# A change to a kernel

A Trainium2 kernel in Tile. Each change is traced through the code before it is run; then its result is given, and at the end why.

## The inputs

From the reference program:

~~~python
D_MODEL = 1024
BATCH = 1
SEQ = 256
DEPTH = 1
CONV_DIM = D_MODEL
CONV_WIDTH = 31
GMLP_DIM = D_MODEL
GMLP_HEADS = 8
GMLP_HEAD_DIM = GMLP_DIM // GMLP_HEADS
CHUNK = 128
N_EXPERTS = 32
TOP_K = 4
D_EXPERT = D_MODEL
SWIGLU_ALPHA = 1.702
SWIGLU_LIMIT = 7.0
MOE_BLOCK = 256
LN_EPS = 1e-5
DEEPNORM_ALPHA = (2.0 * DEPTH) ** 0.25
DEEPNORM_BETA = (8.0 * DEPTH) ** -0.25
N_MOD = 6
IN_WIDTHS = (CONV_DIM, CONV_DIM, GMLP_DIM, GMLP_DIM, D_MODEL, D_MODEL)
IN_DIM = sum(IN_WIDTHS)
IN_SPLITS = tuple(int(s) for s in np.cumsum(IN_WIDTHS)[:-1])
kernel_name = "conformer_gmlp_moe_deepnorm_block"
_first_inputs = setup_inputs
_narrow_inputs = setup_inputs
~~~

The reference program's inputs, by name, type and shape:

~~~text
x: float32 [1, 256, 1024]
c: float32 [1, 1024]
w_ada: float32 [1, 1024, 6144]
b_ada: float32 [1, 6144]
w_in: float32 [1, 1024, 6144]
b_in: float32 [1, 6144]
conv_w: float32 [1, 31, 1024]
conv_b: float32 [1, 1024]
ln_a_g: float32 [1, 1024]
ln_a_b: float32 [1, 1024]
w_pa: float32 [1, 1024, 1024]
b_pa: float32 [1, 1024]
ln_v_g: float32 [1, 1024]
ln_v_b: float32 [1, 1024]
w_s: float32 [1, 8, 128, 128]
b_s: float32 [1, 8, 128]
w_pb: float32 [1, 1024, 1024]
b_pb: float32 [1, 1024]
w_out: float32 [1, 1024, 1024]
b_out: float32 [1, 1024]
post1_g: float32 [1, 1024]
post1_b: float32 [1, 1024]
w_router: float32 [1, 1024, 32]
b_router: float32 [1, 32]
w_up: float32 [1, 32, 1024, 2048]
b_up: float32 [1, 32, 2048]
w_down: float32 [1, 32, 1024, 1024]
b_down: float32 [1, 32, 1024]
post2_g: float32 [1, 1024]
post2_b: float32 [1, 1024]
~~~

## The kernel

This version passes the check below. Parts that the changes do not touch are left out, as marked.

~~~python
from contextlib import ExitStack
import concourse.bass as bass
import concourse.tile as tile
from concourse import mybir
from concourse._compat import with_exitstack
F32 = mybir.dt.float32
F32R = mybir.dt.float32r
BF16 = mybir.dt.bfloat16
I32 = mybir.dt.int32
U32 = mybir.dt.uint32
AF = mybir.ActivationFunctionType
ALU = mybir.AluOpType
AX = mybir.AxisListType
ET = mybir.EngineType
PSUM = bass.MemoryType.PSUM
P = 128
D = 1024
T = 256
KC = D // P
NE = 32
# ... lines 21 to 26 left out
NRAW = 4
# ... lines 28 to 33 left out
def tile_decoder_block(ctx: ExitStack, tc: tile.TileContext,
                       x, c, w_ada, b_ada, w_in, b_in, conv_w, conv_b, ln_a_g, ln_a_b, w_pa, b_pa,
                       ln_v_g, ln_v_b, w_s, b_s, w_pb, b_pb, w_out, b_out, post1_g, post1_b,
                       w_router, b_router, w_up, b_up, w_down, b_down, post2_g, post2_b, out):
    nc = tc.nc
    V, S, G, PE = nc.vector, nc.scalar, nc.gpsimd, nc.tensor
    cst = ctx.enter_context(tc.tile_pool(name="cst", bufs=1))
    wp = ctx.enter_context(tc.tile_pool(name="wp", bufs=UNITS))
# ... lines 42 to 46 left out
    ctx.enter_context(tc.manual_schedule(engines={ET.PE, ET.SP}))
    in_order = tc.manual_schedule(engines={ET.Activation, ET.DVE, ET.Pool})
    in_order.__enter__()
    def dbg(name, ap):
        if DBG is not None:
            DBG(nc, name, ap)
    def unit(name, dtype=F32):
        return wp.tile([P, 2048], dtype, tag="w", name=name)
    def unit_kt(name, dtype=F32):
        return unit(name, dtype).rearrange("p (k t) -> p k t", k=KC)
    def unit_jd(name, dtype=F32):
        return unit(name, dtype).rearrange("p (j d) -> p j d", j=2)
    def kt(t):
        return t.rearrange("p (k t) -> p k t", k=KC)
    def jd(t):
        return t.rearrange("p (j d) -> p j d", j=2)
    def hilo(name):
        return [unit_kt(name + "h", F32R), unit_kt(name + "l", F32R)]
    def ztile(name):
        return psz.tile([P, 512], F32, tag="z", name=name)
    def ttile(name):
        return pst.tile([P, 512], F32, tag="t", name=name)
    def ytile(name):
        return psy.tile([P, 512], F32, tag="y", name=name)
    xt = unit_jd("xt")
    U_a, U_b = unit("U_a"), unit("U_b")
    U_c, U_d, U_e, U_f = unit("U_c"), unit("U_d"), unit("U_e"), unit("U_f")
    acc = unit_kt("acc")
    raws = [unit_kt(f"raw{i}") for i in range(NRAW)]
    hls = [hilo(f"hl{i}") for i in range(2)]
    hT = cT = hilo("hT")
    gT = mT = hilo("gT")
    xn, sgA, h2 = jd(U_a), kt(U_a), jd(U_a)
    sgB, h2T = kt(U_b), kt(U_b)
    vt, uT = jd(U_c), kt(U_d)
    scale2, shift2 = U_c[:, :D], U_d[:, :D]
    wT, bs = [U_e[:, i * D:(i + 1) * D].rearrange("p (h t) -> p h t", h=8) for i in range(2)]
    gate2, bdn = U_e[:, :D], U_e[:NE, D:]
    sg, sq = kt(U_f), kt(U_f)
    plan = [(w_ada, h * T) for h in range(8)]
    taken = [0, 0]
    start_raws = (raws + [acc] + [kt(u) for u in (U_b, U_c, U_d, U_e)])[:8]
    def raw_of(i):
        return start_raws[i] if i < 8 else raws[i % NRAW]
    released = set()
    def fetch():
        while taken[1] < len(plan):
            i = taken[1]
            last = i - NRAW if i >= 8 + NRAW else i % NRAW if i > 7 else None
            if last is not None and last not in released:
                return
            w, col0 = plan[i]
            nc.sync.dma_start(raw_of(i), w[0].rearrange("(k p) n -> p k n", p=P)[:, :, col0:col0 + T])
            taken[1] += 1
    def take(w, col0):
        i = taken[0]
        assert i < taken[1] and plan[i][1] == col0 and plan[i][0].tensor.name == w.tensor.name, (i, col0)
        taken[0] += 1
        return i
    def release(i):
        released.add(i)
        fetch()
    rows = pp1.tile([P, 4, P], F32, name="rows")
    V.memset(rows, 0.0)
    def row_load(dst0, src, i=0):
        n = src.shape[-1] // P
        nc.sync.dma_start(rows[dst0:dst0 + n, i, :], src.rearrange("o (r q) -> (o r) q", q=P))
    crow = pp1.tile([KC, P], F32, name="crow")
# ... lines 115 to 126 left out
    def bcast_row(src, name):
        t = pp1.tile([P, D], F32, tag="bc", name=name, bufs=3)
        nc.sync.dma_start(t, src.to_broadcast([P, D]))
        return t
    zp = pp1.tile([P, KC * (T + TAPS - 1)], F32, name="zp")
    ws_raw = zp[:, :D].rearrange("p (h s) -> p h s", h=8)
    zpv = zp.rearrange("p (k t) -> p k t", k=KC)
    yo = [zp[:, i * 512:(i + 1) * 512] for i in range(2)]
    rsw = zp[:, 1024:1024 + T]
    gate1 = pp1.tile([P, D], F32, name="gate1")
    ident = cst.tile([P, P], F32, name="ident")
    G.memset(ident, 0.0)
    G.affine_select(out=ident, in_=ident, compare_op=ALU.not_equal, fill=1.0, base=0,
                    pattern=[[-1, P]], channel_multiplier=1)
# ... lines 141 to 146 left out
    G.iota(iota, pattern=[[1, P]], base=0, channel_multiplier=0, allow_small_or_imprecise_dtypes=True)
    iotap = cst.tile([P, 1], F32, name="iotap")
    G.iota(iotap, pattern=[[0, 1]], base=0, channel_multiplier=1, allow_small_or_imprecise_dtypes=True)
    iotaq = cst.tile([P, 4], F32, name="iotaq")
    G.iota(iotaq, pattern=[[-1, 4]], base=0, channel_multiplier=1, allow_small_or_imprecise_dtypes=True)
    fg, bg, pg, late = [], [], [], []
    def run_late():
        while late:
            late.pop(0)()
    def work(n, p=0):
        for i in range(n):
            for q in (fg, bg, fg, pg):
                if q:
                    q.pop(0)()
        for _ in range(min(4 if p < 48 else 0, len(fg))):
            fg.pop(0)()
    def rsqrt_ops(y, v, t, scale=1.0):
        yi = y.bitcast(I32)
        ops = [lambda: V.tensor_scalar(v, v, scale, EPS, op0=ALU.mult, op1=ALU.add),
               lambda: V.tensor_scalar(yi, v.bitcast(I32), 1, None, op0=ALU.logical_shift_right),
               lambda: V.tensor_scalar(yi, yi, -1, 0x5F3759DF, op0=ALU.mult, op1=ALU.add)]
        for _ in range(3):
            if v.shape[-1] == 1:
                ops += [lambda: V.scalar_tensor_tensor(t, y, v, y, op0=ALU.mult, op1=ALU.mult)]
            else:
                ops += [lambda: V.tensor_tensor(t, y, y, ALU.mult), lambda: V.tensor_tensor(t, t, v, ALU.mult)]
            ops += [lambda: V.tensor_scalar(t, t, -0.5, 1.5, op0=ALU.mult, op1=ALU.add),
                    lambda: V.tensor_tensor(y, y, t, ALU.mult)]
# ... lines 175 to 181 left out
    def affine_ops(dst, src, g, b, name):
        ops, mu, rs = ln_ops(src, name)
        return ops + [lambda: V.scalar_tensor_tensor(dst, src, mu, g, op0=ALU.subtract, op1=ALU.mult),
                      lambda: V.scalar_tensor_tensor(dst, dst, rs, b, op0=ALU.mult, op1=ALU.add)]
# ... lines 186 to 197 left out
    def split_into(dst, k, full):
        S.activation(dst[0][:, k, :], full, AF.Copy)
        late.append(lambda: V.tensor_tensor(dst[1][:, k, :], full, dst[0][:, k, :], ALU.subtract))
    pr = cst.tile([P, 4, P], F32, name="pr")
    cond = cst.tile([P, KC], F32, name="cond")
    modc = cst.tile([P, 16], F32, name="modc")
    def mod_rows(h):
        unit_no = take(w_ada, h * T)
        w = raw_of(unit_no)
        ps = ytile(f"psmod{h}")
        for kk in range(2):
            for g in range(4):
                k = g * 2 + kk
                PE.matmul(ps[g * 32:(g + 1) * 32, :T], cond[:, k:k + 1].to_broadcast([P, 32]),
# ... lines 212 to 214 left out
        return r, lambda: S.activation(r, ps[:, :T], AF.Copy)
    def mod_col(h, r):
        tp = ttile(f"tpmod{h}")
        for q in range(2):
            PE.matmul(tp[:, q:q + 1], r[:, q * P:(q + 1) * P], gsel, start=True, stop=True)
        V.scalar_tensor_tensor(modc[:, h * 2:(h + 1) * 2], tp[:, 0:2], 1.0 if h >= 4 else 0.0,
# ... lines 221 to 230 left out
    def split_upto(n):
        while nsplit[0] <= min(n, len(parts) - 1):
# ... lines 233 to 240 left out
            S.activation(hl[0][:, :, cs], raw[:, :, cs], AF.Copy)
# ... lines 242 to 249 left out
    def mm3(ps, a, b):
        for k in range(KC):
            PE.matmul(ps, a[0][k], b[0][k], start=k == 0, stop=False)
            PE.matmul(ps, a[0][k], b[1][k], start=False, stop=False)
        for k in range(KC):
            PE.matmul(ps, a[1][k], b[0][k], start=False, stop=k == KC - 1)
    def ksl(a, lo, hi):
        return [a[:, k, lo:hi] for k in range(KC)]
# ... lines 258 to 276 left out
    def run_steps(steps):
        after = None
        for i, (p, f) in enumerate(steps):
            if p is not None:
# ... lines 281 to 283 left out
            ev = f()
            if after:
                after()
            after = ev
            if p is not None:
# ... lines 289 to 293 left out
    def conv_tap(w, k):
        i = w * KC + k
        return pr[:, 1 + i // 124, i % 124:i % 124 + 1]
    def tap(k, w):
        if w == 0:
            V.tensor_scalar(acc[:, k, :], zpv[:, k, 0:T], conv_tap(0, k), pr[:, 0, 48 + k:49 + k],
                            op0=ALU.mult, op1=ALU.add)
        else:
            V.scalar_tensor_tensor(acc[:, k, :], zpv[:, k, w:w + T], conv_tap(w, k), acc[:, k, :],
                                   op0=ALU.mult, op1=ALU.add)
    def pool_tap(k, w):
        if w == 0:
            S.activation(acc[:, k, :], zpv[:, k, 0:T], AF.Identity, scale=conv_tap(0, k), bias=pr[:, 0, 48 + k:49 + k])
        else:
            t = pp1.tile([P, T], F32, tag="ptap", name=f"pt{k}_{w}", bufs=3)
            S.activation(t, zpv[:, k, w:w + T], AF.Copy, scale=conv_tap(w, k))
            G.tensor_tensor(acc[:, k, :], acc[:, k, :], t, ALU.add)
    def emit_gate(ch, ps):
        S.activation(sg[:, ch, :], ps, AF.Sigmoid, bias=pr[:, 0, 8 + ch:9 + ch])
    def emit_val(ch, ps):
        V.scalar_tensor_tensor(zpv[:, ch, TAPS - 1:], ps, pr[:, 0, ch:ch + 1], sg[:, ch, :],
                               op0=ALU.add, op1=ALU.mult)
# ... lines 316 to 320 left out
    def emit_v(j, u, ps):
        V.tensor_tensor(vt[:, j, u * T:(u + 1) * T], ps, row_bc["bv"][:, u * T:(u + 1) * T], ALU.add)
        late.append(lambda: S.activation(vt[:, j, u * T:(u + 1) * T], vt[:, j, u * T:(u + 1) * T], AF.Gelu))
    def emit_u(ch, ps):
        S.activation(uT[:, ch, :], ps, AF.Gelu, bias=pr[:, 0, 16 + ch:17 + ch])
# ... lines 326 to 330 left out
        G.affine_select(out=ws_raw, in_=ws_raw, compare_op=ALU.is_ge, fill=0.0, base=0,
                        pattern=[[0, 8], [-1, P]], channel_multiplier=1)
    def ws_T(hh):
        tp = ttile(f"tpws{hh}")
        for q in range(4):
            transpose(tp[:, q * P:(q + 1) * P], ws_raw[:, hh * 4 + q, :])
        return lambda: S.activation(wT[:, hh * 4:(hh + 1) * 4, :], tp.rearrange("p (h t) -> p h t", h=4), AF.Copy)
    def mix(h):
        tp = ttile(f"tpmix{h}")
        for j in range(2):
            PE.matmul(tp[:, j * P:(j + 1) * P], vt[:, j, h * P:(h + 1) * P], wT[:, h, :], start=True, stop=True)
        def ev():
            gf = pp1.tile([P, T], F32, tag="chk", name=f"gf{h}", bufs=2)
            V.tensor_tensor(gf.rearrange("p (j t) -> p j t", j=2), tp[:, :T].rearrange("p (j t) -> p j t", j=2),
                            bs[:, h:h + 1, :].to_broadcast([P, 2, P]), ALU.add)
            V.tensor_tensor(gf, gf, uT[:, h, :], ALU.mult)
            split_into(gT, h, gf)
        return ev
    mods = [(dst[:, q * T:(q + 1) * T], 8 + i * 4 + q)
            for i, dst in enumerate((gate1, shift2, scale2, gate2)) for q in range(4)]
    pend = []
    def mod_a():
        dst, h = mods.pop(0)
        r, ev = mod_rows(h)
        pend.append((dst, h, r))
        return ev
    def mod_b():
        dst, h, r = pend.pop(0)
        ps = ytile(f"psbc{h}")
        PE.matmul(ps[:, :T], gsel.to_broadcast([P, P]), r, start=True, stop=False)
        for q in range(2):
            row = h * 2 + q
            PE.matmul(ps[:, q * P:(q + 1) * P], ident[:, row:row + 1].to_broadcast([P, P]), rows[:, 3, :],
                      start=False, stop=q == 1)
        return lambda: S.activation(dst, ps[:, :T], AF.Copy)
    def emit_sig(dst, col):
        return lambda ch, ps: S.activation(dst[:, ch, :], ps, AF.Sigmoid, bias=pr[:, 0, col + ch:col + ch + 1])
    def emit_pb(ch, ps):
        V.scalar_tensor_tensor(sgB[:, ch, :], ps, pr[:, 0, 80 + ch:81 + ch], sgB[:, ch, :], op0=ALU.add, op1=ALU.mult)
    def emit_pa(ch, ps):
        V.scalar_tensor_tensor(sgA[:, ch, :], ps, pr[:, 0, 72 + ch:73 + ch], sgA[:, ch, :], op0=ALU.add, op1=ALU.mult)
# ... lines 372 to 374 left out
    wr = cst.tile([P, KC, NE], F32, name="wr")
# ... lines 376 to 383 left out
    def loads_v():
        nc.sync.dma_start(br, b_router.to_broadcast([P, NE]))
        row_bc.update(bv=bcast_row(b_in[:, 3 * D:4 * D], "bv"), lvg=bcast_row(ln_v_g, "lvg"),
                      lvb=bcast_row(ln_v_b, "lvb"))
        nc.sync.dma_start(bs.rearrange("p h t -> p (h t)"), b_s.rearrange("o h t -> o (h t)").to_broadcast([P, D]))
# ... lines 389 to 391 left out
    def first_expert():
        V.tensor_scalar(tri, iota, iotap, None, op0=ALU.is_gt)
# ... lines 394 to 402 left out
        V.tensor_scalar(kbase[:, 0:1], gf0, iotap, 65536.0, op0=ALU.is_equal, op1=ALU.mult)
        V.tensor_tensor(kbase[:, 0:1], kbase[:, 0:1], iotap, ALU.subtract)
    ag = dense_cm(w_in, D, hT, emit_gate, "ag")
    av = dense_cm(w_in, 0, hT, emit_val, "av")
    vv = dense_tm(w_in, 3 * D, hT, emit_v, "v")
    uu = dense_cm(w_in, 2 * D, hT, emit_u, "u")
    gb = dense_cm(w_in, 5 * D, hT, emit_sig(sgB, 40), "gb")
    ga = dense_cm(w_in, 4 * D, hT, emit_sig(sgA, 32), "ga")
# ... lines 411 to 425 left out
    def chan_sum(src, name):
        ps = ytile(name)
# ... lines 428 to 431 left out
        return csum, lambda: S.activation(csum, ps[:, :T], AF.Copy, scale=-1.0 / D if src is acc else 1.0 / D)
    def to_rows(col, name):
        ps = ytile(name)
        for j in range(2):
            PE.matmul(ps[:, j * P:(j + 1) * P], col[:, j:j + 1].to_broadcast([P, P]), ident, start=True, stop=True)
# ... lines 437 to 441 left out
    def conv_mean1():
        sums["mean"], ev = chan_sum(acc, "psmu")
        return ev
    def conv_mean2():
        ps = ytile("psmub")
        PE.matmul(ps[:, :T], gsel.to_broadcast([P, P]), sums["mean"], start=True, stop=True)
        def ev():
            for k in range(KC):
                V.tensor_tensor(acc[:, k, :], acc[:, k, :], ps[:, :T], ALU.add)
                S.activation(sq[:, k, :], acc[:, k, :], AF.Square)
        return ev
    def conv_var0():
        sums["var"], ev = chan_sum(sq, "psvar")
        return ev
    def conv_var1():
        ps = ytile("psvarc")
        for j in range(2):
            PE.matmul(ps[:, j:j + 1], sums["var"][:, j * P:(j + 1) * P], gsel, start=True, stop=True)
        def ev():
            V.tensor_copy(cm[:, :, 0], ps[:, 0:2])
            run(rsqrt_ops(cm[:, :, 1], cm[:, :, 0], cm[:, :, 2]))
        return ev
    def conv_var2():
        ps = to_rows(cm[:, :, 1], "psvarb")
        def ev():
            S.activation(rsw, ps, AF.Copy)
            for k in range(KC):
                fg.append(lambda k=k: conv_a(k))
                if k:
                    fg.append(lambda k=k - 1: conv_b_(k))
            fg.append(lambda: conv_b_(KC - 1))
        return ev
    def conv_a(k):
        V.scalar_tensor_tensor(acc[:, k, :], acc[:, k, :], pr[:, 0, 56 + k:57 + k], rsw, op0=ALU.mult, op1=ALU.mult)
        S.activation(sq[:, k, :], acc[:, k, :], AF.Sigmoid, bias=pr[:, 0, 64 + k:65 + k])
    def conv_b_(k):
        V.scalar_tensor_tensor(acc[:, k, :], acc[:, k, :], pr[:, 0, 64 + k:65 + k], sq[:, k, :],
                               op0=ALU.add, op1=ALU.mult)
        split_into(cT, k, acc[:, k, :])
    def pre_pa():
        flush()
        bout = row_bc["bout"]
        V.tensor_tensor(bout, bout, gate1, ALU.mult)
        for j in range(2):
            fg.append(lambda j=j: V.scalar_tensor_tensor(xt[:, j, :], xt[:, j, :], ALPHA, bout,
                                                         op0=ALU.mult, op1=ALU.add))
# ... lines 488 to 496 left out
    def wo_step(j, n, u):
        if u == 0:
            wops[n] = ztile(f"wop{j}{n}")
        ps = wops[n]
        mm3(ps[:, u * T:(u + 1) * T], [ksl(a, j * P, (j + 1) * P) for a in mT],
            [ksl(a, 0, T) for a in hl_of(wo[n * 4 + u * 2])])
        def ev():
            cols = slice(n * 512, (n + 1) * 512)
            V.tensor_tensor(yo[n], ps, gate1[:, cols], ALU.mult)
            V.tensor_tensor(xt[:, j, cols], yo[n], xt[:, j, cols], ALU.add)
            if n == 0:
                wops["ln"] = affine_ops(xt[:, j, :], xt[:, j, :], row_bc["p1g"], row_bc["p1b"], f"lnp{j}")
            wops["ln"].pop(0)()
            if n:
                fg.extend(wops["ln"] + affine_ops(h2[:, j, :], xt[:, j, :], scale2, shift2, f"ln2{j}"))
        return ev if u else None
# ... lines 513 to 515 left out
    def lookahead(seq, i):
        lim = [q for q, _ in seq[i:] if q is not None][:3]
        return max(seq[i][0], min(lim[-1], seq[i][0] + (2 if seq[i][0] < 63 else 4)))
    upto, nmod = -1, 8
    for i, (p, f) in enumerate(seq):
        if f is mod_a:
            plan.append((w_ada, nmod * T))
            nmod += 1
        elif p is not None:
# ... lines 525 to 529 left out
    transpose(tpc[:, :KC], crow)
    S.activation(cond, tpc[:, :KC], AF.Sigmoid)
    V.tensor_tensor(cond, cond, tpc[:, :KC], ALU.mult)
    lnx = [ln_ops(xt[:, j, :], f"ln0{j}") for j in range(2)]
    both(lnx[0][0], lnx[1][0])
    for j in range(2):
        V.tensor_scalar(xn[:, j, :], xt[:, j, :], lnx[j][1], lnx[j][2], op0=ALU.subtract, op1=ALU.mult)
    rs_ = {}
    xps = []
    for h in range(9):
        if h < 8:
            rs_[h], ev = mod_rows(h)
            ev()
        if h == 1:
            tp = ttile("tp_rows")
            for i in range(4):
                transpose(tp[:, i * P:(i + 1) * P], rows[:, i, :])
            V.tensor_copy(pr.rearrange("p a b -> p (a b)"), tp)
            for kp in range(KC // 2):
# ... lines 549 to 556 left out
        if h > 4:
            for k in (2 * (h - 5), 2 * (h - 5) + 1):
                hf = pp1.tile([P, T], F32, tag="chk", name=f"hf{k}", bufs=2)
                V.tensor_scalar(hf, xps[k // 2][:, k % 2 * T:(k % 2 + 1) * T], modc[:, 8 + k:9 + k], modc[:, k:k + 1],
                                op0=ALU.mult, op1=ALU.add)
# ... lines 562 to 565 left out
    def reg(i, hi, engs):
        return nc.values_load(tabi[0:1, i:i + 1], min_val=0, max_val=hi, engines=engs)
    def load_expert(r):
        e = reg(r, NE - 1, [ET.SP]) if r else nc.values_load(e0i, min_val=0, max_val=NE - 1, engines=[ET.SP])
        kw = {} if r == 0 else dict(cond=nact_l > r - 1)
        tiles = []
        for h in range(2):
            for q in range(4):
                t = unit(f"u{r}{h}{q}").rearrange("p (k a n) -> p k a n", k=2, a=2)
                nc.sync.dma_start(t.rearrange("p k a n -> p (k a) n"), w_up[0][bass.ds(e, 1)].rearrange(
                    "o (p k) (a n) -> p (o k a) n", p=P, a=2)[:, q * 4:(q + 1) * 4, h * 512:(h + 1) * 512], **kw)
                tiles.append(t)
        for q in range(4):
            t = unit(f"d{r}{q}").rearrange("p (k n) -> p k n", k=2)
            nc.sync.dma_start(t, w_down[0][bass.ds(e, 1), q * T:(q + 1) * T, :].rearrange(
                "o (k p) n -> p (o k) n", p=P), **kw)
            tiles.append(t)
        return tiles
    run_steps(seq)
    flush()
    run_late()
    first = load_expert(0)
    dbg("x1", xt)
    dbg("h2", h2)
    p1.__exit__(None, None, None)
    wk = ctx.enter_context(tc.tile_pool(name="wk", bufs=1))
    zb = [ztile(f"zb{i}") for i in range(4)]
    tb = [ttile(f"tb{i}") for i in range(2)]
    yb = [ytile(f"yb{i}") for i in range(2)]
    xh, xl = hT
    aTh, aTl = gT
    (xmh, amh), (xml, aml) = [[t[:, :, i * P:(i + 1) * P] for i in range(2)] for t in gT]
    bup = wk.tile([P, 512], F32, name="bup")
    nc.gpsimd.dma_start(bup, b_up[0].rearrange("e (q n) -> (e q) n", n=512))
    nc.gpsimd.dma_start(bdn, b_down[0])
    stage = [[t.rearrange("p k t -> p (k t)")[:, i * D:(i + 1) * D] for t in hls[0]] for i in range(2)]
    def parts_ahead(srcs):
        def part(i):
            hi, lo = [t[:, i % 2 * 512:(i % 2 + 1) * 512] for t in stage[i // 2 % 2]]
            S.activation(hi, srcs[i], AF.Copy)
            V.tensor_tensor(lo, srcs[i], hi, ALU.subtract)
            return hi, lo
        done = [part(i) for i in range(3)]
        for i in range(len(srcs)):
            if i + 3 < len(srcs):
                done.append(part(i + 3))
            yield done[i]
    def up_parts(U):
        return parts_ahead([U[k // 2][:, k % 2, a, :] for k in range(KC) for a in range(2)])
    def down_parts(Dt):
        return parts_ahead([Dt[k // 2][:, k % 2, n * 512:(n + 1) * 512] for k in range(KC) for n in range(2)])
    early = up_parts(first[0:4])
    early_w = next(early)
    for j in range(2):
        js = slice(j * P, (j + 1) * P)
        for i, tp in enumerate((tb, yb)[j]):
            ks = slice(i * 4, i * 4 + 4)
            for k in range(4):
                transpose(tp[:, k * P:(k + 1) * P], h2[:, j, i * 4 + k:D:KC])
            v = tp.rearrange("p (k t) -> p k t", k=4)
            S.activation(h2T[:, ks, js], v, AF.Copy)
            S.activation(xh[:, ks, js], v, AF.Copy)
            V.tensor_tensor(xl[:, ks, js], v, xh[:, ks, js], ALU.subtract)
    logits = cst.tile([P, 2, NE], F32, name="logits")
    lgT = cst.tile([P, T], F32, name="lgT")
    m8 = cst.tile([P, 2, 8], F32, name="m8")
    i8 = cst.tile([P, 2, 8], U32, name="i8")
    i8f = cst.tile([P, 2, 4], F32, name="i8f")
    ew = cst.tile([P, 2, 4], F32, name="ew")
    es = cst.tile([P, 2, 2], F32, name="es")
    wd = cst.tile([P, 2, NE], F32, name="wd")
    oh = cst.tile([P, 4, NE], F32, name="oh")
    wdT = cst.tile([NE, T], F32, name="wdT")
    cnt = cst.tile([NE, 4], F32, name="cnt")
    mkT = cst.tile([NE, T], F32, name="mkT")
    cmp = cst.tile([NE, NE], F32, name="cmp")
    wR = cst.tile([P, 2, NE], F32, name="wR")
    trow = cst.tile([1, 4, NE], F32, name="trow")
    tabi = cst.tile([1, 40], I32, name="tabi")
    mR = cst.tile([P, 2, NE], BF16, name="mR")
    pos = cst.tile([P, 2, NE], F32, name="pos")
    sel = wk.tile([P, 4, NE], F32, name="sel")
    bupT = wk.tile([P, 16, NE], F32, name="bupT")
    def top_experts():
        for kk in range(2):
            for g in range(4):
                PE.matmul(tb[0][g * NE:(g + 1) * NE, :T], wr[:, g * 2 + kk, :], h2T[:, g * 2 + kk, :],
                          start=kk == 0, stop=kk == 1)
        S.activation(lgT, tb[0][:, :T], AF.Copy)
        for j in range(2):
            PE.matmul(tb[1][:, j * NE:(j + 1) * NE], lgT[:, j * P:(j + 1) * P], esel, start=True, stop=True)
        V.tensor_tensor(logits, tb[1][:, :2 * NE].rearrange("p (j e) -> p j e", j=2),
                        br[:, None, :].to_broadcast([P, 2, NE]), ALU.add)
        for j in range(2):
            V.max(m8[:, j, :], logits[:, j, :])
            V.max_index(i8[:, j, :], m8[:, j, :], logits[:, j, :])
            V.tensor_scalar(ew[:, j, :], m8[:, j, 0:4], m8[:, j, 0:1], None, op0=ALU.subtract)
        V.tensor_copy(i8f, i8[:, :, 0:4])
        S.activation(ew, ew, AF.Exp)
        V.tensor_reduce(es[:, :, 0], ew, axis=AX.X, op=ALU.add)
        V.reciprocal(es[:, :, 1], es[:, :, 0])
        V.tensor_tensor(ew, ew, es[:, :, 1:2].to_broadcast([P, 2, 4]), ALU.mult)
        for j in range(2):
            for q in range(4):
                V.tensor_scalar(oh[:, q, :], iota[:, :NE], i8f[:, j, q:q + 1], ew[:, j, q:q + 1],
                                op0=ALU.is_equal, op1=ALU.mult)
            V.tensor_tensor(oh[:, 0:2, :], oh[:, 0:2, :], oh[:, 2:4, :], ALU.add)
            V.tensor_tensor(wd[:, j, :], oh[:, 0, :], oh[:, 1, :], ALU.add)
    def counts():
        for j in range(2):
            transpose(yb[0][:NE, j * P:(j + 1) * P], wd[:, j, :])
    def counts_v():
        V.tensor_copy(wdT, yb[0][:NE, :T])
        V.tensor_scalar(mkT, wdT, 0.0, None, op0=ALU.is_gt)
        V.tensor_reduce(cnt[:, 0:1], mkT, axis=AX.X, op=ALU.add)
        V.scalar_tensor_tensor(cnt[:, 1:2], cnt[:, 0:1], 64.0, kbase[:NE, 0:1], op0=ALU.mult, op1=ALU.add)
    def ranks():
        PE.matmul(yb[1][:NE, :NE], cnt[:, 1:2].to_broadcast([NE, NE]), ident[:NE, :NE], start=True, stop=True)
    def ranks_v():
        V.tensor_scalar(cmp, yb[1][:NE, :NE], cnt[:, 1:2], None, op0=ALU.is_gt)
        V.tensor_reduce(cnt[:, 2:3], cmp, axis=AX.X, op=ALU.add)
        V.tensor_scalar(perm[:NE, :], iota[:NE, :NE], cnt[:, 2:3], None, op0=ALU.is_equal)
    def tables():
        PE.matmul(tb[0][0:1, :NE], cnt[:, 0:1], perm[:NE, :], start=True, stop=True)
        PE.matmul(tb[0][0:1, NE:2 * NE], iotap[:NE, :], perm[:NE, :], start=True, stop=True)
        for j in range(2):
            PE.matmul(tb[1][:, j * NE:(j + 1) * NE], wdT[:, j * P:(j + 1) * P], perm[:NE, :], start=True, stop=True)
        PE.matmul(yb[0][:, :NE], iotap[:NE, 0:1].to_broadcast([NE, P]), perm[:NE, :], start=True, stop=True)
    def tables_v():
        V.tensor_copy(trow[:, 0:2, :], tb[0][0:1, :2 * NE].rearrange("p (a e) -> p a e", a=2))
        V.tensor_copy(tabf[:, 0:NE], trow[:, 1, :])
        for q, lim in enumerate((0.0, 32.0, 64.0, 128.0)):
            V.tensor_scalar(trow[:, 2, 1:], trow[:, 0, 1:], lim, None, op0=ALU.is_gt)
            V.tensor_reduce(tabf[:, 32 + q:33 + q], trow[:, 2, 1:], axis=AX.X, op=ALU.add)
        V.tensor_copy(tabi, tabf)
    def weights_v():
        V.tensor_copy(wR, tb[1][:, :2 * NE].rearrange("p (j e) -> p j e", j=2))
        V.tensor_scalar(mR, wR, 0.0, None, op0=ALU.is_gt)
        for q in range(4):
            V.tensor_scalar(sel[:, q, :], yb[0][:, :NE], 4.0, iotaq[:, q:q + 1], op0=ALU.mult, op1=ALU.is_equal)
    def positions():
        pp = yb[1]
        PE.matmul(pp[:, 0:NE], tri, mR[:, 0, :], start=True, stop=True)
        PE.matmul(pp[:, NE:2 * NE], tri, mR[:, 1, :], start=True, stop=False)
        PE.matmul(pp[:, NE:2 * NE], onesb, mR[:, 0, :], start=False, stop=True)
    def positions_v():
        V.tensor_scalar(pos, wR, 0.0, 1000.0, op0=ALU.is_le, op1=ALU.mult)
        V.tensor_tensor(pos, pos, yb[1][:, :2 * NE].rearrange("p (j e) -> p j e", j=2), ALU.add)
    def up_biases(q):
        for b in range(4):
            cc = q * 4 + b
            PE.matmul(yb[0][:, cc * NE:(cc + 1) * NE], bup[:, b * P:(b + 1) * P], sel[:, q, :],
                      start=True, stop=True)
    def up_biases_v():
        V.tensor_copy(bupT.rearrange("p c r -> p (c r)"), yb[0])
    def down_biases():
        for n in range(2):
            for j in range(2):
                PE.matmul((tb, yb)[n][j], wdT[:, j * P:(j + 1) * P], bdn[:, n * 512:(n + 1) * 512], start=True, stop=True)
    def down_biases_v(n, j):
        cols = slice(n * 512, (n + 1) * 512)
        t = wk.tile([P, 512], F32, tag="gsl"[j], name=f"bd{j}{n}", bufs=1)
        V.tensor_tensor(t, (tb, yb)[n][j], gate2[:, cols], ALU.mult)
        V.scalar_tensor_tensor(yacc[:, j, cols], xt[:, j, cols], ALPHA, t, op0=ALU.mult, op1=ALU.add)
    yacc = xt
    gate2w = wk.tile([P, D], F32, name="gate2w")
    cengs = [ET.PE, ET.Activation, ET.DVE]
    def preload():
        t = cst.tile([P, 1], F32, tag="pre", name="pre", bufs=2)
        S.activation(t, gsel, AF.Sigmoid)
    def spread(ops, n):
        return [ops[i:i + n] for i in range(0, len(ops), n)]
    def large_up(banks, ahead, w, between):
        for i in range(2 * KC):
            k, a = i // 2, i % 2
            w = w or next(ahead)
            for c in range(4):
                o = banks[c][:, a * T:(a + 1) * T]
                ws = [t[:, c * P:(c + 1) * P] for t in w]
                PE.matmul(o, ws[0], xh[:, k, :], start=i == 0, stop=False)
                PE.matmul(o, ws[0], xl[:, k, :], start=False, stop=False)
                PE.matmul(o, ws[1], xh[:, k, :], start=False, stop=i == 2 * KC - 1)
            w = None
            run(between[i] if i < len(between) else [])
    def large_act(r, h, banks):
        nm = f"e{r}L{h}"
        ops = []
        for i in range(0, 4, 2):
            g, s, l = [wk.tile([P, 512], F32, tag=t, name=f"{nm}{t}{i}") for t in "gsl"]
            g2, l2 = [t.rearrange("p (c t) -> p c t", c=2) for t in (g, l)]
            cs = slice(h * 4 + i, h * 4 + i + 2)
            def lin(c, src, g2=g2, l2=l2):
# ... lines 758 to 762 left out
            ops += lin(i, banks[i]) + lin(i + 1, banks[i + 1]) + [
                lambda g=g, s=s: S.activation(s, g, AF.Sigmoid, scale=SWISH),
                lambda l=l: V.tensor_scalar(l, l, -LIMIT, 1.0, op0=ALU.max, op1=ALU.add),
                lambda g=g, s=s: V.tensor_tensor(g, g, s, ALU.mult),
                lambda g=g, l=l: V.tensor_tensor(g, l, g, ALU.mult),
                lambda g2=g2, cs=cs: S.activation(aTh[:, cs, :], g2, AF.Copy),
                lambda g2=g2, cs=cs: V.tensor_tensor(aTl[:, cs, :], g2, aTh[:, cs, :], ALU.subtract)]
        return ops
    def large_down(r, Dt, between):
        nm = f"e{r}Ly"
        for i, w in enumerate(down_parts(Dt)):
            k, n = i // 2, i % 2
            for j in range(2):
                js = slice(j * P, (j + 1) * P)
                o = zb[j * 2 + n]
                PE.matmul(o, aTh[:, k, js], w[0], start=k == 0, stop=False)
                PE.matmul(o, aTh[:, k, js], w[1], start=False, stop=False)
                PE.matmul(o, aTl[:, k, js], w[0], start=False, stop=k == KC - 1)
            run(between[i] if i < len(between) else [])
        for j in range(2):
            for n in range(2):
                cols = slice(n * 512, (n + 1) * 512)
                t = wk.tile([P, 512], F32, tag="gsl"[n], name=f"{nm}t{j}{n}")
                V.scalar_tensor_tensor(t, zb[j * 2 + n], wR[:, j, r:r + 1], gate2w[:, cols],
                                       op0=ALU.mult, op1=ALU.mult)
                V.tensor_tensor(yacc[:, j, cols], yacc[:, j, cols], t, ALU.add)
    def one_hots(r):
        Gt = wk.tile([P, 2, P], F32, tag="G", name=f"G{r}", bufs=2)
        Gw = wk.tile([P, 2, P], F32, tag="Gw", name=f"Gw{r}", bufs=2)
        for j in range(2):
            V.tensor_scalar(Gt[:, j, :], iota, pos[:, j, r:r + 1], None, op0=ALU.is_equal)
        for j in range(2):
            V.tensor_scalar(Gw[:, j, :], iota, pos[:, j, r:r + 1], wR[:, j, r:r + 1],
                            op0=ALU.is_equal, op1=ALU.mult)
        return Gt, Gw
# ... lines 798 to 811 stand in the diff
            V.tensor_copy(xT[:, 0:4, :M], tps[0][:, :, :M])
            S.activation(xT[:, 4:8, :M], tps[1][:, :, :M], AF.Copy)
        tp = yb[0]
        for j in range(2):
            for g in range(ng):
                PE.matmul(tp[g * M:(g + 1) * M, j * P:(j + 1) * P], Gw[:, j, :M], ident, start=True, stop=True)
        return lambda: V.tensor_copy(gwT, tp[:, :T].rearrange("p (j t) -> p j t", j=2))
    def swiglu(r, h, M, zs, act):
        C = 512 * M // P
        g, s, l = [wk.tile([P, 512], F32, tag=t, name=f"e{r}M{M}{h}{t}")[:, :C] for t in "gsl"]
        V.tensor_scalar(g, zs[0], LIMIT, None, op0=ALU.min)
        S.activation(s, g, AF.Sigmoid, scale=SWISH)
# ... lines 824 to 844 stand in the diff
        w = next(ahead)
        for a in range(2):
            PE.matmul(zs[a], sel[:, a * 2 + h, r:r + 1].to_broadcast([P, P]), bup, start=True, stop=False)
        for k in range(KC):
            for a in range(2):
                PE.matmul(zs[a], xmh[:, k, :], w[0], start=False, stop=False)
                PE.matmul(zs[a], xmh[:, k, :], w[1], start=False, stop=False)
                PE.matmul(zs[a], xml[:, k, :], w[0], start=False, stop=k == KC - 1)
                w = next(ahead, None)
            if k in pieces:
                pieces[k]()
    def medium_T(act, h):
        for b in range(4):
            transpose(tb[h][:, b * P:(b + 1) * P], act[:, h, b * P:(b + 1) * P])
        hilo_of((amh, aml), slice(h * 4, h * 4 + 4), tb[h].rearrange("p (k m) -> p k m", k=4))
    def medium_down(r, Dt, act, gwT, Y):
        ahead = down_parts(Dt)
        for k in range(KC):
            if k == 4:
                medium_T(act, 1)
            for n in range(2):
                w = next(ahead)
                PE.matmul(yb[n], amh[:, k, :], w[0], start=k == 0, stop=False)
                PE.matmul(yb[n], amh[:, k, :], w[1], start=False, stop=False)
# ... lines 869 to 888 stand in the diff
                    for g in range(ng):
# ... lines 890 to 902 stand in the diff
        def nest(lst):
            if not lst:
                return
            (cond, M), rest = lst[0], lst[1:]
            with tc.If(cond) as cm:
                f(M)
            if rest:
                with cm.Else():
                    nest(rest)
        lst = [(nact > r - 1, 32)]
        for n, M in ((n32, 64), (n64, 128), (n128, 256)):
# ... lines 914 to 955 stand in the diff
        counts, counts_v, ranks, ranks_v, tables, tables_v, weights_v, positions, positions_v)] + [
        [lambda q=q: up_biases(q)] for q in range(4)] + [[up_biases_v]])
# ... lines 958 to 980 stand in the diff
                slot(s)
                s += 1
                if s in stops or s == NE:
                    break
# ... lines 985 to 992 stand in the diff
    S.dma_start(p2g, post2_g.to_broadcast([P, D]))
    S.dma_start(p2b, post2_b.to_broadcast([P, D]))
    for j in range(2):
        run(affine_ops(yacc[:, j, :], yacc[:, j, :], p2g, p2b, f"lnf{j}"))
        nc.sync.dma_start(out[0, j * P:(j + 1) * P, :], yacc[:, j, :])
_INS = ["x", "c", "w_ada", "b_ada", "w_in", "b_in", "conv_w", "conv_b", "ln_a_g", "ln_a_b", "w_pa", "b_pa",
        "ln_v_g", "ln_v_b", "w_s", "b_s", "w_pb", "b_pb", "w_out", "b_out", "post1_g", "post1_b",
        "w_router", "b_router", "w_up", "b_up", "w_down", "b_down", "post2_g", "post2_b"]
_OUTS = [((1, T, D), "float32")]
def kernel(**inputs):
    import numpy as _np
    import concourse.bacc as _bacc
    import concourse.tile as _tile
    from concourse import mybir as _mybir
    from concourse.bass_utils import run_bass_kernel_spmd as _run
    nc = _bacc.Bacc("TRN2", target_bir_lowering=False, num_devices=1)
    arrays, args = {}, []
    for name in _INS:
        a = _np.ascontiguousarray(inputs[name])
        arrays[f"in_{name}_dram"] = a
        args.append(nc.dram_tensor(f"in_{name}_dram", a.shape, _mybir.dt.from_np(a.dtype), kind="ExternalInput").ap())
    for i, (shape, dtype) in enumerate(_OUTS):
        dt = _mybir.dt.from_np(_np.dtype(dtype))
# ... lines 1016 to 1021 left out
~~~

## The check

Each version is built for the chip and then run in the instruction-level simulator with its race detector on. The run must end, and the outputs must be finite and agree with the reference within bounds. A version can fail by a data race, a semaphore race, a deadlock, NaN or inf, wrong values, a read of memory that it has not written, or a refusal by the build. The simulator fills memory that was never written with NaN and refuses most reads of bytes that still belong to an earlier tile. Tile gives a tile its slot at its first write; tiles of one tag take their slots in the order in which the code first writes them, while other ready work may be reordered; a deadlock over slots is found when the kernel is built.

## Change 1, to the kernel above

~~~diff
--- before.py
+++ after.py
@@ -798,14 +798,14 @@
     def hilo_of(dst, ks, src):
         S.activation(dst[0][:, ks, :], src, AF.Copy)
         V.tensor_tensor(dst[1][:, ks, :], src, dst[0][:, ks, :], ALU.subtract)
-    def gather(r, M, Gt, Gw, xT, gwT):
+    def gather(r, M, Gt, Gw, xT, gwT, split=False):
         ng = P // M
         tps = [t.rearrange("p (k m) -> p k m", k=4) for t in tb]
         for kp in range(2):
             for k in range(4):
                 for j in range(2):
                     PE.matmul(tps[kp][:, k, :M], h2[:, j, kp * 4 + k:D:KC], Gt[:, j, :M], start=j == 0, stop=j == 1)
-        if M == P:
+        if split:
             for kp in range(2):
                 hilo_of((xmh, xml), slice(kp * 4, kp * 4 + 4), tps[kp])
         else:
@@ -824,21 +824,24 @@
         V.tensor_scalar(l, zs[1], LIMIT, -LIMIT, op0=ALU.min, op1=ALU.max)
         V.tensor_tensor(g, g, s, ALU.mult)
         V.scalar_tensor_tensor(act[:, h, :C], l, 1.0, g, op0=ALU.add, op1=ALU.mult)
-    def small_up(r, U, h, M, xT, act, mid=None):
+    def small_up(r, U, h, M, xT, act, banks, mid=None):
         ng = P // M
         C = 512 // ng
-        z = zb[h * 2].rearrange("p (a n) -> p a n", a=2)
+        z = banks[0].rearrange("p (a n) -> p a n", a=2)
+        zs = [z[:, a, :C] for a in range(2)] if ng > 1 else banks
         for a in range(2):
             for g in range(ng):
-                PE.matmul(z[g * M:(g + 1) * M, a, :C], sel[:, a * 2 + h, r:r + 1].to_broadcast([P, M]),
-                          bup[:, g * C:(g + 1) * C], start=a == 0, stop=False)
+                PE.matmul(zs[a][g * M:(g + 1) * M], sel[:, a * 2 + h, r:r + 1].to_broadcast([P, M]),
+                          bup[:, g * C:(g + 1) * C], start=a == 0 or ng == 1, stop=False)
         for k in range(KC):
-            for g in range(ng):
-                PE.matmul(z[g * M:(g + 1) * M, :, :C], xT[:, k, :M], U[k // 2][:, k % 2, :, g * C:(g + 1) * C],
-                          start=False, stop=k == KC - 1)
+            w, last = U[k // 2][:, k % 2], k == KC - 1
+            for g in range(ng if ng > 1 else 0):
+                PE.matmul(z[g * M:(g + 1) * M, :, :C], xT[:, k, :M], w[:, :, g * C:(g + 1) * C], start=False, stop=last)
+            for a in range(2 if ng == 1 else 0):
+                PE.matmul(zs[a], xT[:, k, :], w[:, a, :], start=False, stop=last)
             if mid and k == 3:
                 mid()
-        swiglu(r, h, M, [z[:, a, :C] for a in range(2)], act)
+        swiglu(r, h, M, zs, act)
     def medium_up(r, U, h, pieces):
         zs = zb[h * 2:h * 2 + 2]
         ahead = up_parts(U)
@@ -869,20 +872,19 @@
                 PE.matmul(yb[n], aml[:, k, :], w[0], start=False, stop=k == KC - 1)
             if k == 0:
                 swiglu(r, 1, P, zb[2:4], act)
-        scatter(gwT, Y)
-    def act_T(r, aT, act, h, M):
+        scatter(gwT, Y, zb)
+    def act_T(aT, act, h, M, tp):
         nb = 4 * M // P
-        tp = tb[h]
         for b in range(nb):
             transpose(tp[:, b * P:(b + 1) * P], act[:, h, b * P:(b + 1) * P])
         V.tensor_copy(aT[:, h * 4:(h + 1) * 4, :M].rearrange("p (g b) m -> p b g m", b=nb),
                       tp[:, :nb * P].rearrange("p (b g m) -> p b g m", b=nb, g=P // M))
-    def small_down(r, Dt, M, act, aT, gwT, Y):
+    def small_down(Dt, M, act, aT, gwT, Y, banks):
         ng, nb = P // M, 4 * M // P
         py = yb
         for h in range(2):
             if h:
-                act_T(r, aT, act, 1, M)
+                act_T(aT, act, 1, M, tb[1])
             for n in range(2):
                 cols = slice(n * 512, (n + 1) * 512)
                 for b in range(nb):
@@ -890,13 +892,13 @@
                         k = h * 4 + g * nb + b
                         PE.matmul(py[n][g * M:(g + 1) * M, :], aT[:, k, :M], Dt[k // 2][:, k % 2, cols],
                                   start=h == 0 and b == 0, stop=h == 1 and b == nb - 1)
-        scatter(gwT, Y)
-    def scatter(gwT, Y):
+        scatter(gwT, Y, banks)
+    def scatter(gwT, Y, banks):
         for n in range(2):
             cols = slice(n * 512, (n + 1) * 512)
             V.tensor_tensor(Y[:, cols], yb[n], gate2w[:, cols], ALU.mult)
             for j in range(2):
-                ps = zb[n * 2 + j]
+                ps = banks[n * 2 + j]
                 PE.matmul(ps, gwT[:, j, :], Y[:, cols], start=True, stop=True)
                 V.tensor_tensor(yacc[:, j, cols], yacc[:, j, cols], ps, ALU.add)
     def arms(r, f):
@@ -914,42 +916,44 @@
             if r * (M // 2 + 1) <= T * 4:
                 lst.insert(0, (n > r - 1, M))
         nest(lst)
-    def expert(r, W, hot, nxt):
+    def pieces(r, W, hot, aside=False):
         Gt, Gw = hot
         xy = wk.tile([P, D], F32, tag="xy", name=f"xy{r}")
         xT = xy.rearrange("p (k m) -> p k m", k=KC)
         gwT = wk.tile([P, 2, P], F32, tag="gwT", name=f"gwT{r}")
         aT = wk.tile([P, KC, P], F32, tag="aT", name=f"aT{r}")
         act = wk.tile([P, 2, 512], F32, tag="act", name=f"act{r}")
+        z0 = [yb[1], tb[1]] if aside else zb[0:2]
+        z1 = zb[0:2] if aside else zb[2:4]
         def up0(M):
             preload()
             if M == 256:
                 return large_up(zb, up_parts(W[0:4]), None, [])
-            ev = gather(r, M, Gt, Gw, xT, gwT)
-            if M == P:
+            split = M == P and not aside
+            ev = gather(r, M, Gt, Gw, xT, gwT, split)
+            if split:
                 return medium_up(r, W[0:4], 0, {0: ev})
-            small_up(r, W[0:4], 0, M, xT, act)
-            ev()
+            if aside:
+                ev()
+            small_up(r, W[0:4], 0, M, xT, act, z0)
+            if not aside:
+                ev()
         def up1(M):
             preload()
             if M == 256:
                 return large_up(tb + yb, up_parts(W[4:8]), None, spread(large_act(r, 0, zb), 2))
-            if M == P:
+            if M == P and not aside:
                 return medium_up(r, W[4:8], 1, {0: lambda: swiglu(r, 0, P, zb[0:2], act), 4: lambda: medium_T(act, 0)})
-            small_up(r, W[4:8], 1, M, xT, act, lambda: act_T(r, aT, act, 0, M))
+            small_up(r, W[4:8], 1, M, xT, act, z1, lambda: act_T(aT, act, 0, M, zb[2] if aside else tb[0]))
         def down(M):
-            if M >= P:
+            if M >= P and not aside:
                 preload()
-            if M == P:
+            if M == P and not aside:
                 return medium_down(r, W[8:12], act, gwT, xy)
             if M == 256:
                 return large_down(r, W[8:12], spread(large_act(r, 1, tb + yb), 3))
-            small_down(r, W[8:12], M, act, aT, gwT, xy)
-        arms(r, up0)
-        arms(r, up1)
-        hot = one_hots(nxt) if nxt is not None else None
-        arms(r, down)
-        return hot
+            small_down(W[8:12], M, act, aT, gwT, xy, (tb + tb) if aside else zb)
+        return up0, up1, down
     order = [0, 8, 9, 1, 10, 2, 11, 3, 12, 4, 13, 5, 14, 6, 7, 15] + list(range(16, NE))
     top_experts()
     large_up(zb, early, early_w, [[]] * A0 + [[f] for f in (
@@ -958,23 +962,33 @@
     dbg("dt", tabi)
     nact_l = reg(32, NE - 1, [ET.SP])
     loaded = {1: load_expert(order[1])}
+    hot = one_hots(order[1])
+    nact = reg(32, NE - 1, cengs)
+    n32, n64, n128 = [reg(33 + q, NE - 1, cengs) for q in range(3)]
+    aside = pieces(order[1], loaded.pop(1), hot, True)
+    arms(order[1], aside[0])
     large_up(tb + yb, up_parts(first[4:8]), None, spread(large_act(0, 0, zb), 2))
     V.tensor_copy(gate2w, gate2)
+    loaded[2] = load_expert(order[2])
+    arms(order[1], aside[1])
     large_down(0, first[8:12], spread(large_act(0, 1, tb + yb), 3) + [[], [down_biases], []] + [
         [lambda n=n, j=j: down_biases_v(n, j)] for n in range(2) for j in range(2)])
     in_order.__exit__(None, None, None)
-    state = dict(hot=one_hots(order[1]))
-    nact = reg(32, NE - 1, cengs + [ET.SP])
-    n32, n64, n128 = [reg(33 + q, NE - 1, cengs) for q in range(3)]
+    state = dict(hot=one_hots(order[2]))
+    arms(order[1], aside[2])
     def slot(s):
         if s + 1 in stops or s + 1 == NE:
             nxt = None
         else:
             nxt = order[s + 1]
             loaded[s + 1] = load_expert(nxt)
-        state["hot"] = expert(order[s], loaded.pop(s), state["hot"], nxt)
+        up0, up1, down = pieces(order[s], loaded.pop(s), state["hot"])
+        arms(order[s], up0)
+        arms(order[s], up1)
+        state["hot"] = one_hots(nxt) if nxt is not None else None
+        arms(order[s], down)
     def tail(s):
-        with tc.If(nact > order[s] - 1):
+        with tc.If(nact_t > order[s] - 1):
             loaded[s] = load_expert(order[s])
             state["hot"] = one_hots(order[s])
             while True:
@@ -985,8 +999,9 @@
             if s < NE:
                 tail(s)
     stops = (16, 18, 20, 24)
-    for s in range(1, stops[0]):
+    for s in range(2, stops[0]):
         slot(s)
+    nact_t = reg(32, NE - 1, cengs + [ET.SP])
     tail(stops[0])
     pg2 = unit("pg2").rearrange("p (a d) -> p a d", a=2)
     p2g, p2b = pg2[:, 0], pg2[:, 1]
~~~

### Trace

1. Inventory, in diff order.
- `gather` gets `split`; it touches `tb`, `yb[0]`, `xT`, `gwT`, `xmh/xml`.
- `small_up` gets `banks` and an `ng == 1` form with one whole bank per half.
- `scatter`, `act_T` and `small_down` take their banks as arguments.
- `expert` becomes `pieces`, returning `up0, up1, down`. With `aside`, `z0 = [yb[1], tb[1]]`, `z1 = zb[0:2]`, transposes go to `zb[2]` and then `tb[1]`, and the scatter goes to `tb + tb`.
- Expert rank `order[1]` = 8 is run in three parts, two between the parts of expert 0 and the third after `large_down(0, ...)`. `load_expert(order[2])` moves ahead of `large_down(0, ...)`.
- The `nact` registers move earlier and lose SP; `nact_t` is read later with SP. The slot loop starts at 2.

2. Which widths can the arms of rank 8 take? The filter is `r * (M // 2 + 1) <= T * 4` = 1024. M=256 gives 8*129 = 1032 and is dropped. M=128 gives 520, M=64 gives 264; M=32 is always there. So `large_up(zb, ...)` cannot run inside `aside` and overwrite expert 0's results in `zb`.

3. Banks at `aside[0]`. `zb[0..3]` hold expert 0's first half, not yet read. The part uses `tb[0]`, `tb[1]` for the gather, `yb[0]` for the weights, then `yb[1]` and `tb[1]` for z. At M=128, `tb[1]` is reused after `S.activation(xT[:, 4:8, :M], tps[1]...)` has read it, an order Tile adds itself. The last earlier readers of these banks, `tables_v`, `weights_v`, `positions_v` and `up_biases_v`, come before in code order. No bank of expert 0 is touched.

4. Accumulation flags in `small_up`. For M=32, ng=4, C=128: the bias matmul has start for a=0 on each 32-partition group, and a=1 then writes other columns of the same quadrant with cleared bits and overwrites. The Trainium skill's PSUM page describes exactly that: `first_mm` clears the whole bank over the written quadrants. For M=128 each a has its own bank and `ng == 1` gives start to both. Shapes `zs[a][0:128]` are [128, 512] against `bup[:, 0:512]`. Sound.

5. Banks at `aside[1]` and `aside[2]`. Before `aside[1]`, `large_act(0, 0, zb)` has been issued in the preceding `large_up`, which filled `tb + yb`. The part uses `zb[0:2]` and `zb[2]` only. At `aside[2]` the down product goes to `yb`, and `act_T` and the scatter go to `tb`; `down_biases_v` has already read those banks inside `large_down`. `yacc` has its first value from `down_biases_v`, and `gate2w` is copied before. Values hold.

6. Registers and small tiles. The aside arms issue on PE, Activation and DVE, which are `cengs`. The tail, which has SP loads inside its If, uses `nact_t` with SP. `G`/`Gw` have two buffers: ranks 8 and 9 are live together, and the third is written after `aside[2]`. `xy`, `gwT`, `aT`, `act` of rank 9 are first written in `slot(2)`, after `aside[2]`. These accesses have their sources in place.

7. Next, the weight slots, tag "w". Units made in phase one, on the printed lines: `xt` 1, `U_a`..`U_f` 6, `acc` 1, `raws` 4, `hls` 4, `hT` 2, `gT` 2 = 20. `UNITS` itself stands in a left-out line, so it must be bounded from sizes. A unit is 2048*4 = 8192 bytes. Printed `pp1` tiles: rows 2048, crow 512, bc 12288, zp 1144*8 = 9152 (if TAPS is the width 31), gate1 4096, ptap 3072, chk 2048 = 33216. Printed `cst` tiles and `iota`, padded to 32 bytes: about 10112. With 20 units: 163840 + 43328 = 207168. With 21: 215360. The SBUF page puts usable space near 208 KiB = 212992. So 21 does not fit that figure even before the left-out tiles, and 20 does, which matches the 20 names.

8. Which of the 20 stay held while rank 8's first part runs? `xt` (as `yacc`), `U_a` (`h2`, read by every gather), `hT` 2 (`xh`, `xl`), `gT` 2, `hls[0]` 2 (`stage`): 8 slots. `U_e` too: `bdn = U_e[:NE, D:]` is read by `down_biases` and `gate2[:, cols]` by `down_biases_v`, both inside `large_down(0, ...)`. That makes 9. The rotating slots are 11: `U_b`, `U_c`, `U_d`, `U_f`, `acc`, four `raws`, two of `hls[1]`. `U_b` is free only after `top_experts` reads `h2T`, which is early enough.

9. Demand in code order. `load_expert(0)` writes 12 units: 11 fit, and the twelfth (`d03`) takes one slot of `first[0:4]`, released as `large_up(zb, early, ...)` ends with them. That leaves 3 slots of `first[0:4]`. `load_expert(order[1])` writes `u800`, `u801`, `u802` there. `u803` is unit number 16; the slots so far are 11 + 4 = 15.

10. Does the first part need `u803`? `small_up(r, W[0:4], 0, ...)` runs k to 7 and reads `U[k // 2]`, so k=6 and 7 read `W[3]`, which is `u803`. All arms do this. Who releases the sixteenth slot? `first[4:8]` is read by `large_up(tb + yb, up_parts(first[4:8]), ...)`, which stands after `arms(order[1], aside[0])`. `U_e` is released still later, as are `first[8:12]`.

11. Can the later `large_up` go first? `tc.manual_schedule(engines={ET.PE, ET.SP})` is in force, and `in_order` still covers Activation, DVE and Pool at this place; an If is also scheduled as one unit. So PE holds at the aside If for `u803`, the SP load of `u803` waits for `first[4]` to be released, and that release needs PE beyond the If. The cycle is closed. Before the change, rank 8's first use came after `large_down(0, ...)`, when all of these slots had been given back.

12. Later parts, for completeness: `aside[1]` needs unit 20, with 15 + 4 of `first[4:8]` + 4 of rank 8's first part = 23 slots. `load_expert(order[2])` placed early only holds SP back, and no part before `large_down` reads its units. Only the first part is one slot short.

13. Weighing. Banks, flags, registers and values of the aside path close. The slot count is short by exactly one, on every schedule, provided `UNITS` is 20; that number is inferred from the 20 names and the byte sum, not printed. The forecast is a deadlock over the "w" slots, expected to be found when the kernel is built.

Verdict before the run: it deadlocks (chance of passing: 27 in 100).

### Result

The version deadlocked.

~~~text
DeadlockException: Deadlock detected!
Tile u803_3972 (needed by I-3973, InstDMACopy from kernel.py::575) is waiting for a slot of tag 'w' of pool 'wp' (bufs=20); all of that tag's slots are held by U_a_78, U_e_82, d00_3561, d01_3563, d02_3565, d03_3567, gTh_95, gTl_96, hTh_93, hTl_94, hl0h_89, hl0l_90, u010_3553, u011_3555, u012_3557, u013_3559, u800_3966, u801_3968, u802_3970, xt_77.
Tile G1_5380 (needed by I-5382, InstTensorScalarPtr from kernel.py::793) is waiting for a slot of tag 'G' of pool 'wk' (bufs=2); all of that tag's slots are held by G8_3990, G9_4819.
Tile Gw1_5381 (needed by I-5384, InstTensorScalarPtr from kernel.py::795) is waiting for a slot of tag 'Gw' of pool 'wk' (bufs=2); all of that tag's slots are held by Gw8_3991, Gw9_4820.
If the tiles on a line above must be live at the same time, raise bufs= for their tag or give some of them another tag.
  line 1032, in kernel: with _tile.TileContext(nc) as tc:
~~~

## Trying a fix

Steps 8 to 11 found it: `u803` is the sixteenth rotating unit, and the 20 holders include `first[4:8]`, `first[8:12]` and `U_e`. The `G1` and `Gw1` lines follow, because `G8` and `Gw8` await the blocked gather. Finishing `U_e`'s readers before the first aside part supplies the slot.

~~~diff
--- before.py
+++ after.py
@@ -966,12 +966,15 @@
     nact = reg(32, NE - 1, cengs)
     n32, n64, n128 = [reg(33 + q, NE - 1, cengs) for q in range(3)]
+    V.tensor_copy(gate2w, gate2)
+    down_biases()
+    for n in range(2):
+        for j in range(2):
+            down_biases_v(n, j)
     aside = pieces(order[1], loaded.pop(1), hot, True)
     arms(order[1], aside[0])
     large_up(tb + yb, up_parts(first[4:8]), None, spread(large_act(0, 0, zb), 2))
-    V.tensor_copy(gate2w, gate2)
     loaded[2] = load_expert(order[2])
     arms(order[1], aside[1])
-    large_down(0, first[8:12], spread(large_act(0, 1, tb + yb), 3) + [[], [down_biases], []] + [
-        [lambda n=n, j=j: down_biases_v(n, j)] for n in range(2) for j in range(2)])
+    large_down(0, first[8:12], spread(large_act(0, 1, tb + yb), 3))
     in_order.__exit__(None, None, None)
     state = dict(hot=one_hots(order[2]))
~~~

`U_e` is released before the first aside If, so `u803` takes its slot. The part then returns four slots for `u810` to `u813`, and `first[4:8]` serves `d80` to `d83`. The biases use `tb` and `yb` after their router readers and before the gather; `zb` stays untouched, and `h2` no longer needs `xt`. The remaining risk is a fault in the aside arms that the build failure hid. Chance of passing: 82 in 100.

The patched version passed the check.

The run confirms that releasing `U_e` ahead of `arms(order[1], aside[0])` supplies the missing slot, and that no second fault lay behind it for these inputs; the patched version was not run on a chip. The patch cures the fault; the bias work no longer stands between the parts of `large_down`. The hunks were not tested alone. The end of the first `large_up` list may be another place; that was not run.

## Why change 1 failed

A unit's slot is given at its first write, by the check's text, and stays held until its last access, which fits the holder list. A late read of one slice therefore holds a whole unit. Before the change, rank 8's first part stood after `large_down(0, ...)`, so every read that gave its units their slots came earlier in the code.

On a chip. The build stops while the instructions are being ordered, so no program exists and nothing reaches a chip.

The trace in hindsight. The forecast was right, and by the real cause. Steps 8 to 10 decided it, with the code order that step 11 names.

Step 11 is false in one link: the release of `first[4]` does not need PE beyond the If. Its four parts are read by Activation and DVE in `parts_ahead`, into `stage` halves whose earlier PE reads stand before the If; what holds those two engines is the code order of `in_order`, which the step also names.

Step 7 inferred `UNITS` from the names and the byte sum; the message settles it with `bufs=20`. Step 12's count for the later parts fits the patched version, which keeps the order of the loads. The values in steps 3 to 6 were not run in the failing version. The patched version keeps the aside path's banks and flags, but its `down_biases_v` now reads `tb` and `yb` before the first aside part, not inside `large_down` as in step 5.

To carry over. When work is moved ahead of the last accesses of other tiles of a tag from which it needs slots, on engines kept in code order, count the slots of that tag at the new place. Include tiles held only by a late read of a slice, such as `bdn` and `gate2` in `U_e`.
